# A change to a kernel

A Trainium2 kernel in Tile. Each change is traced through the code before it is run; then its result is given, and at the end why.

## The inputs

From the reference program:

~~~python
D_MODEL = 1024
BATCH = 1
SEQ = 512
DEPTH = 1
N_MEM = 256
NSA_WIDTH = D_MODEL // 2
HG_WIDTH = D_MODEL - NSA_WIDTH
NSA_HEAD_DIM = 64
NSA_HEADS = NSA_WIDTH // NSA_HEAD_DIM
NSA_KV_GROUPS = 2
NSA_HPG = NSA_HEADS // NSA_KV_GROUPS
CMP_BLOCK = 32
CMP_STRIDE = 16
CMP_HIDDEN = 256
SEL_BLOCK = 64
SEL_TOP_N = 16
WINDOW = 512
Q_BLOCK = 128
FORCE_BONUS = 1.0e4
HG_KEY_DIM = 128
HG_VAL_DIM = 128
HG_HEADS = HG_WIDTH // HG_VAL_DIM
HG_CHUNK = 64
XA_HEADS = 4
XA_HEAD_DIM = D_MODEL // XA_HEADS
MOE_GROUPS = 4
MOE_EXPERTS_PER_GROUP = 8
MOE_N_EXPERTS = MOE_GROUPS * MOE_EXPERTS_PER_GROUP
MOE_TOP_K = 2
MOE_D_FF = 512
MOE_BLOCK = 128
DEEPNORM_ALPHA = (2.0 * DEPTH) ** 0.25
DEEPNORM_BETA = (8.0 * DEPTH) ** -0.25
LN_EPS = 1e-5
RMS_EPS = 1e-6
NEG_INF = -1e30
NSA_Q_COLS = NSA_HEADS * NSA_HEAD_DIM
NSA_KV_COLS = NSA_KV_GROUPS * NSA_HEAD_DIM
NSA_GATE_COLS = NSA_HEADS * 3
HG_QF_COLS = HG_HEADS * HG_KEY_DIM
HG_IV_COLS = HG_HEADS * HG_VAL_DIM
~~~

The reference program's inputs, by name, type and shape:

~~~text
x: float32 [1, 512, 1024]
mem: float32 [1, 256, 1024]
w_in: float32 [1, 1024, 3352]
cmp_pe_k: float32 [1, 32, 64]
cmp_pe_v: float32 [1, 32, 64]
cmp_w1_k: float32 [1, 2048, 256]
cmp_w2_k: float32 [1, 256, 64]
cmp_w1_v: float32 [1, 2048, 256]
cmp_w2_v: float32 [1, 256, 64]
nsa_norm_g: float32 [1, 512]
hg_lb_logits: float32 [2, 512]
hg_norm_g: float32 [1, 128]
w_out: float32 [1, 1024, 1024]
ln1_g: float32 [1, 1024]
ln1_b: float32 [1, 1024]
xa_wq: float32 [1, 1024, 1024]
xa_wk: float32 [1, 1024, 1024]
xa_wv: float32 [1, 1024, 1024]
xa_wo: float32 [1, 1024, 1024]
ln2_g: float32 [1, 1024]
ln2_b: float32 [1, 1024]
moe_w_group: float32 [1, 1024, 4]
moe_b_group: float32 [1, 4]
moe_w_expert: float32 [1, 1024, 32]
moe_b_expert: float32 [1, 32]
moe_w_gate: float32 [1, 32, 1024, 512]
moe_w_up: float32 [1, 32, 1024, 512]
moe_w_down: float32 [1, 32, 512, 1024]
ln3_g: float32 [1, 1024]
ln3_b: float32 [1, 1024]
~~~

## The kernel

This version passes the check below. Parts that the changes do not touch are left out, as marked.

~~~python
from contextlib import ExitStack
from itertools import zip_longest
import numpy as np
import concourse.bacc as bacc
import concourse.bass as bass
import concourse.tile as tile
from concourse import mybir
from concourse.bass_utils import run_bass_kernel_spmd
F32 = mybir.dt.float32
F32R = mybir.dt.float32r
BF16 = mybir.dt.bfloat16
I32 = mybir.dt.int32
U8 = mybir.dt.uint8
AF = mybir.ActivationFunctionType
OP = mybir.AluOpType
AX = mybir.AxisListType
P = 128
S = 512
D = 1024
NT = S // P
KD = D // P
NEG = -1e30
ALPHA = 2.0 ** 0.25
LN_EPS = 1e-5
RMS_EPS = 1e-6
NE = 32
SLOTS = 2 * S
FF = 512
RING_A, RING_B, RING_C = 7, 12, 1
EARLY, FILLS = 5, (1, 1, 1, 2)
NOWHERE = 65536.0
FITS = "an expert has at most 512 tokens"
def body(ctx, tc, A, out):
    nc = tc.nc
    V, SC, PO, PE, SP = nc.vector, nc.scalar, nc.gpsimd, nc.tensor, nc.sync
    const = ctx.enter_context(tc.tile_pool(name="const", bufs=1))
    lnp = ctx.enter_context(tc.tile_pool(name="lnp", bufs=4))
    cP = ctx.enter_context(ExitStack())
    psum = cP.enter_context(tc.tile_pool(name="psum", bufs=1, space=bass.MemoryType.PSUM))
    cA = ctx.enter_context(ExitStack())
    cna = cA.enter_context(tc.tile_pool(name="cna", bufs=1))
    soft = cA.enter_context(tc.tile_pool(name="soft", bufs=2))
    strm = cA.enter_context(tc.tile_pool(name="strm", bufs=3))
    one = cA.enter_context(tc.tile_pool(name="one", bufs=1))
    res = cA.enter_context(tc.tile_pool(name="res", bufs=1))
    cR = ctx.enter_context(ExitStack())
    two = cR.enter_context(tc.tile_pool(name="two", bufs=1, side="right"))
    def slot(tag, name, shape, dt=F32):
        pool = res if tag[0] == "x" else one if tag[0] == "r" else two
        return pool.tile([P] + list(shape), dt, name=name, tag=tag)
    BANKS = {"ps": 4, "pj": 2, "ph": 2}
    turn = [0]
    def bank(name, tag=None):
        if tag is None:
            tag = ("ps", "pj", "ps", "ph", "ps", "pj", "ps", "ph")[turn[0] % 8]
            turn[0] += 1
        return psum.tile([P, 512], F32, name=name, tag=tag, bufs=BANKS[tag])
    def f(ap):
        return ap.bitcast(F32)
    def mm(o, l, r, start, stop):
        PE.matmul(o, l, r, start=start, stop=stop, skip_group_check=True)
    def mm3(o, lh, ll, rh, rl, start, stop):
        mm(o, lh, rh, start, False)
        mm(o, lh, rl, False, False)
        mm(o, ll, rh, False, stop)
    def parts(hi, lo, src, scale=None):
        if scale is None:
            SC.copy(hi, src)
            V.tensor_tensor(lo, src, f(hi), OP.subtract)
        else:
            SC.activation(hi, src, AF.Copy, scale=scale)
            V.scalar_tensor_tensor(lo, src, scale, f(hi), op0=OP.mult, op1=OP.subtract)
    SC.preload_act_table_set("natural_log_exp_and_others")
    xn = [slot(f"r{a}", f"xn{a}", [2, D]) for a in range(2)]
    for i in range(NT):
        (SP if i % 2 == 0 else SC).dma_start(xn[i // 2][:, i % 2, :], A["x"][0, i * P:(i + 1) * P, :])
    jmp = soft.tile([P, P], F32, name="jmp", tag="Pt")
    PO.iota(jmp, pattern=[[1, P]], base=0, channel_multiplier=-1, allow_small_or_imprecise_dtypes=True)
    ident = const.tile([P, P], F32, name="ident")
    V.tensor_scalar(ident, jmp, 0.0, None, op0=OP.is_equal)
    identb = cna.tile([P, P], BF16, name="identb")
    V.tensor_scalar(identb, jmp, 0.0, None, op0=OP.is_equal)
    maskb = cna.tile([P, P], BF16, name="maskb")
    V.tensor_scalar(maskb, jmp, 0.0, NEG, op0=OP.is_gt, op1=OP.mult)
    before = const.tile([P, P], BF16, name="before")
    V.tensor_scalar(before, jmp, 0.0, None, op0=OP.is_gt)
    ones = cna.tile([P, P], F32, name="ones")
    PO.memset(ones, 1.0)
    epsr = const.tile([P, 2], F32, name="epsr")
    PO.memset(epsr[:, 0:1], RMS_EPS)
    PO.memset(epsr[:, 1:2], LN_EPS)
    sm = soft.tile([48, P], F32, name="sm", tag="Pt")
    PO.memset(sm, 0.0)
    SP.dma_start(sm[0:8, :], A["hg_lb_logits"].rearrange("r (h k) -> (r h) k", k=P))
    SP.dma_start(sm[8:12, :], A["nsa_norm_g"].rearrange("o (c p) -> (o c) p", p=P))
    SP.dma_start(sm[12:13, :], A["hg_norm_g"])
    SP.dma_start(sm[16:32, :], A["cmp_pe_k"][0].rearrange("(j r) d -> j (r d)", r=2))
    SP.dma_start(sm[32:48, :], A["cmp_pe_v"][0].rearrange("(j r) d -> j (r d)", r=2))
    win = A["w_in"][0]
    def stream(todo, look=2, place={}, halves=None, in_order=0, on_dve=0):
        halves = halves or [(n, a) for n in range(len(todo)) for a in range(2)]
        raws = {}
        for n in range(len(halves) + look):
            if n < len(halves):
                t, a = halves[n]
                w = sum(s.shape[1] for s in todo[t])
                raw = cna.tile([P, 4, w], F32, name="raw", tag="raw", bufs=3)
# ... lines 108 to 112 left out
            if n >= look:
# ... lines 114 to 116 left out
                else:
                    hl = strm.tile([P, 2, 4, raw.shape[2]], F32R, name="hl", tag="hl", bufs=3)
# ... lines 119 to 123 left out
    def proj_parts(ws, rhs, outs):
        for a in range(2):
            w = next(ws)
            for c, o in enumerate(outs):
                cs = slice(c * P, (c + 1) * P)
                for k in range(4):
                    n = 4 * a + k
                    mm3(o, w[:, 0, k, cs], w[:, 1, k, cs], rhs(0, n), rhs(1, n), n == 0, n == KD - 1)
                yield
    def proj_T(ws, rhs, outs):
        for _ in proj_parts(ws, rhs, outs):
            pass
    def proj_N(ws, lhs, outs, ends=None):
        for a in range(2):
            w = next(ws)
            for i, o in enumerate(outs):
                for k in range(4):
                    n = 4 * a + k
                    mm3(o, lhs(0, n, i), lhs(1, n, i), w[:, 0, k, :], w[:, 1, k, :], n == 0 and i % 2 == 0, n == KD - 1)
                if a == 1 and ends:
                    ends(i)
    def halves_of_banks(name, n, tag=None):
        bs = [bank(name, tag) for _ in range(n // 2)]
        return bs, [bs[i // 2][:, (i % 2) * 256:(i % 2) * 256 + 256] for i in range(n)]
    def cols(c, n):
        return win[:, c:c + n]
    c0 = 1304
    CF, CQ, CI, CG = c0 + 512, c0, c0 + 1024, c0 + 1536
# ... lines 152 to 157 left out
    for i in range(NT):
        for a in range(2):
            ps = bank("pst")
            for k in range(4):
                PE.transpose(ps[:, k * P:(k + 1) * P], xn[i // 2][:, i % 2, (4 * a + k) * P:(4 * a + k + 1) * P], ident)
            ts = slice(i * P, (i + 1) * P)
            parts(xT[0][a][:, :, ts], xT[1][a][:, :, ts], ps.rearrange("p (k t) -> p k t", t=P))
    def x_rhs(r, n):
        return xT[r][n // 4][:, n % 4, :]
    def x_lhs(r, n, i):
        return xT[r][n // 4][:, n % 4, i * P:(i + 1) * P]
    CT = slot("r3", "CT", [2, 2, S])
    pk = [bank("psc") for _ in range(2)]
# ... lines 171 to 176 left out
    KK = [slot(f"k{s}", f"KK{s}", [2, 2, S], F32R) for s in range(2)]
# ... lines 178 to 187 left out
    smT = cna.tile([P, 48], F32, name="smT")
# ... lines 189 to 191 left out
    lbt = cna.tile([P, 4, 4], F32, name="lbt")
# ... lines 193 to 199 left out
    lb = cna.tile([P, 2, 4], F32, name="lb")
    V.tensor_tensor(lb[:, 0, :], lbt[:, 1, :], lbt[:, 3, :], OP.mult)
    V.tensor_scalar(lb[:, 1, :], lb[:, 0, :], -1.0, 1.0, op0=OP.mult, op1=OP.add)
    lm = cna.tile([P, 8, P], U8, name="lm")
    xor = soft.tile([P, 2, P], I32, name="xor", tag="PT", bufs=3)
# ... lines 205 to 207 left out
    xf = soft.tile([P, 2, P], F32, name="xf", tag="PT", bufs=3)
# ... lines 209 to 215 left out
    QS = [slot(f"q{a}", f"QS{a}", [4, S], F32R) for a in range(2)]
# ... lines 217 to 229 left out
    VN = slot("r5", "VN", [2, NT * 256])
    CMs = VN[:, 1].rearrange("p (a c) -> p a c", a=2)
    VN = VN[:, 0].rearrange("p (i c) -> p i c", c=256)
# ... lines 233 to 238 left out
    gT = soft.tile([24, S], F32, name="gT", tag="Pt")
# ... lines 240 to 243 left out
    G = cna.tile([P, NT, 24], F32, name="G")
# ... lines 245 to 271 left out
    hid = soft.tile([P, 2, 256], F32, name="hid", tag="PT", bufs=3)
# ... lines 273 to 283 left out
    for c in range(2):
        PE.transpose(ps[:, c * P:(c + 1) * P], hid[:, c * P:(c + 1) * P], ident)
    hT = spare[:, 256:512].rearrange("p (c t) -> p c t", t=P)
    V.tensor_copy(hT, ps[:, 0:256].rearrange("p (c t) -> p c t", t=P))
    hv = spare[:, 512:1024].rearrange("p (g c r n) -> p g c r n", g=2, c=2, n=32)
    for g in range(2):
        V.tensor_copy(hv[:, g], hT[:, :, 64 + 32 * g:96 + 32 * g].unsqueeze(2).to_broadcast([P, 2, 4, 32]))
    ps = bank("pskc", "ph")
    for c in range(2):
        mm(ps[:, 0:64], w2[0][:, c, :], hT[:, c, 0:64], c == 0, c == 1)
    KC = slot("r2", "KC", [2, 8, P], F32R)
    PO.memset(f(KC), 0.0)
# ... lines 296 to 299 left out
    VC = cna.tile([P, 2, 2, P], F32, name="VC")
# ... lines 301 to 313 left out
    CC = slot("r3", "CC", [2, 2, S])
# ... lines 315 to 321 left out
    for i in range(NT):
# ... lines 323 to 326 left out
        st = soft.tile([P, 3, 8], F32, name="sct")
# ... lines 328 to 344 left out
    ON = slot("x1", "ON", [4, S])
    def nsa_pair(hp, fill=None):
        g = hp // 2
        oT = bank("oT", "ps")
        PTs = {}
        for b in range(2):
            for r in range(2):
                h = 2 * hp + r
                Pt = soft.tile([P, 1280], F32, name="Pt")
                st = soft.tile([P, 3, 4], F32, name="st")
# ... lines 355 to 373 left out
                PT = soft.tile([P, 1280], F32, name="PT", bufs=3)
# ... lines 375 to 387 left out
            for j in range(NT):
                for r in range(2):
                    n = (NT - j) * P
                    mm(oT[r * 64:(r + 1) * 64, j * P:S], VN[:, j, b * P + g * 64:b * P + g * 64 + 64],
                       PTs[r][:, offt[j]:offt[j] + n], b == 0 and j == 0, False)
        mm(oT, VC[:, g, hp % 2, :], PcT[:, g, :], False, True)
        SC.copy(ON[:, hp, :], oT)
    Q0 = slot("x0", "Q0", [4, S])
    F_ = slot("r0", "F", [4, S])
    K_ = slot("r1", "K", [4, S])
    def hgrn_f():
        for c in range(2):
            pf = [bank("psf", "pj") for _ in range(2)]
            proj_T(ws, x_rhs, pf)
            hs = slice(2 * c, 2 * c + 2)
            for n in range(2):
                V.tensor_scalar(K_[:, 2 * c + n, :], pf[n], -43.0, None, op0=OP.max)
            SC.activation(K_[:, hs], K_[:, hs], AF.Exp, scale=-1.0)
            SC.activation(K_[:, hs], K_[:, hs], AF.Ln, bias=1.0)
            SC.activation(K_[:, hs], K_[:, hs], AF.Exp, scale=-1.0)
            for n in range(2):
                h = 2 * c + n
# ... lines 410 to 412 left out
    def hgrn_q():
        for c in range(2):
            pf = [bank("psq", "pj") for _ in range(2)]
            proj_T(ws, x_rhs, pf)
            for n in range(2):
                SC.copy(Q0[:, 2 * c + n], pf[n])
    HI = slot("r4", "HI", [NT, 512])
    def hgrn_i():
        for c in range(2):
            bs, os_ = halves_of_banks("psi", NT, "pj")
            proj_N(ws, x_lhs, os_)
            for n in range(2):
                SC.copy(HI[:, 2 * n:2 * n + 2, c * 256:(c + 1) * 256], bs[n].rearrange("p (i c) -> p i c", c=256))
    KL = K_
    OH = Q0
    def hgrn_head(h):
        ATT = cna.tile([P, 1280], F32, name="ATT", bufs=2)
        AD = ATT[:, 0:S].rearrange("p (a t) -> p a t", t=P)
        PO.memset(AD, 0.0)
        def level_out(n, lhs, rhs):
            ps = bank("psl", "ph")
            for a in range(4):
                ts = slice(a * P, (a + 1) * P)
                mm(ps[:, ts], lhs[:, ts], rhs[:, ts], a == 0, a == 3)
            V.copy_predicated(AD, lm[:, n, :].unsqueeze(1).to_broadcast([P, 4, P]),
                              ps.rearrange("p (a t) -> p a t", t=P))
        qu, kl, cm = QU[:, h], KL[:, h], F_[:, h]
        CM = CMs[:, h % 2]
# ... lines 441 to 454 left out
        QK = soft.tile([P, 3, P], F32, name="QK", tag="Pt")
# ... lines 456 to 476 left out
    QU = slot("r2", "QU", [4, S])
    def nsa(hp):
        for _ in nsa_pair(hp):
            pass
    def hgrn(*heads):
        for _ in zip_longest(*[hgrn_head(h) for h in heads]):
            pass
# ... lines 484 to 491 left out
    HG = slot("q0", "HG", [4, S])
    SG = slot("t3", "SG", [4, S])
    def gates():
        for c in range(2):
            pf = [bank("psgt", "pj") for _ in range(2)]
            yield from proj_parts(ws, x_rhs, pf)
            for n in range(2):
                V.tensor_copy(HG[:, 2 * c + n, :], pf[n])
# ... lines 500 to 503 left out
    def rms(rr, pr, n):
        SC.activation(rr, pr, AF.Ln, scale=1.0 / n, bias=epsr[:, 0:1])
        SC.activation(rr, rr, AF.Exp, scale=-0.5)
    SQ = slot("r1", "SQ", [4, S])
    RR = slot("r4", "RR", [4, S])
# ... lines 509 to 514 left out
    HH, HL, NH = (slot(f"t{r}", f"mix{r}", [4, S], F32R) for r in range(3))
    NL = slot("q1", "NL", [4, S], F32R)
    def wcols(nm):
        return [[A[nm][0][:, c * 256:(c + 1) * 256]] for c in range(4)]
    def gated():
        for h in range(0, 4, 2):
            hs = slice(h, h + 2)
            V.tensor_scalar(SG[:, hs], HG[:, hs], -43.0, None, op0=OP.max)
            SC.activation(SG[:, hs], SG[:, hs], AF.Exp, scale=-1.0)
            SC.activation(SG[:, hs], SG[:, hs], AF.Ln, bias=1.0)
            SC.activation(SG[:, hs], SG[:, hs], AF.Exp, scale=-1.0)
            V.tensor_tensor(SG[:, hs], SG[:, hs], HG[:, hs], OP.mult)
            V.tensor_tensor(OH[:, hs], OH[:, hs], SG[:, hs], OP.mult)
            SC.copy(HH[:, hs], OH[:, hs])
            V.tensor_tensor(HL[:, hs], OH[:, hs], f(HH[:, hs]), OP.subtract)
    wo_ = stream(wcols("w_out"), halves=[(0, 1), (1, 1), (0, 0), (1, 0), (2, 1), (2, 0), (3, 1), (3, 0)])
    om = {}
    def out_half(c, hi, lo, first, ends=None):
        w = next(wo_)
        if first:
            om[c] = halves_of_banks("psm", NT, ("pj", "ph", None, None)[c])[1]
        for i, o in enumerate(om[c]):
            ts = slice(i * P, (i + 1) * P)
            for k in range(4):
                mm3(o, hi[:, k, ts], lo[:, k, ts], w[:, 0, k, :], w[:, 1, k, :], first and k == 0 and i % 2 == 0,
                    not first and k == 3)
            if ends:
                ends(i)
            yield
    def fills():
        n = 0
        for _ in fill:
            n += 1
            yield
        gated()
        for _ in ws:
            pass
        for c in range(2):
            yield from out_half(c, HH, HL, True)
    fl = fills()
    def steps():
        for n in FILLS:
            for _ in range(n):
                next(fl)
            yield
# ... lines 560 to 564 left out
    for c in range(4):
        sq = soft.tile([P, S], F32, name="sq", tag="PT", bufs=3)
# ... lines 567 to 571 left out
    rr = soft.tile([P, S], F32, name="rr", tag="PT", bufs=3)
# ... lines 573 to 577 left out
    def bcast_rows(t, names):
        for n, nm in enumerate(names):
            SP.dma_start(t[:, n, :], A[nm].to_broadcast([P, D]))
        return t
    stats = {}
    def statistics(xs, i, c, key, n):
        if (key, i) not in stats:
            stats[key, i] = lnp.tile([P, 4, 6], F32, name="bst")[:, 0:n, :]
        V.bn_stats(stats[key, i][:, c, :], xs)
    def residual(xs, ps, i, c, key):
        V.scalar_tensor_tensor(xs, xs, ALPHA, ps, op0=OP.mult, op1=OP.add)
        statistics(xs, i, c, key, 4)
    def moments(i, key):
        ag = lnp.tile([P, 4], F32, name="bag")
        mean, rs = ag[:, 0:1], ag[:, 2:3]
        V.bn_aggr(ag[:, 0:2], stats[key, i].rearrange("p a b -> p (a b)"))
        V.tensor_scalar(mean, mean, -1.0, None, op0=OP.mult)
        SC.activation(rs, ag[:, 1:2], AF.Ln, bias=epsr[:, 1:2])
        SC.activation(rs, rs, AF.Exp, scale=-0.5)
        return mean, rs
    def normalise(xt, mean, rs, gb):
        V.scalar_tensor_tensor(xt, xt, mean, gb[:, 0, :], op0=OP.add, op1=OP.mult)
        V.scalar_tensor_tensor(xt, xt, rs, gb[:, 1, :], op0=OP.mult, op1=OP.add)
# ... lines 601 to 604 left out
    def tok(x, i):
        return x[i // 2][:, i % 2, :]
    for c, half in ((0, 0), (1, 0), (2, 1), (2, 0), (3, 1), (3, 0)):
        cs = slice(c * 256, (c + 1) * 256)
# ... lines 609 to 616 left out
    for m in range(2):
        SP.dma_start(mn[:, m, :], A["mem"][0, m * P:(m + 1) * P, :])
    mT = [slot(f"r{4 + r}", f"mT{r}", [KD, 256], F32R) for r in range(2)]
    for m in range(2):
        for a in range(2):
            ps = bank("psmt")
            for k in range(4):
                PE.transpose(ps[:, k * P:(k + 1) * P], mn[:, m, (4 * a + k) * P:(4 * a + k + 1) * P], ident)
            ks, ts = slice(4 * a, 4 * a + 4), slice(m * P, (m + 1) * P)
            parts(mT[0][:, ks, ts], mT[1][:, ks, ts], ps.rearrange("p (k t) -> p k t", t=P))
    XV = [slot(f"r{r}", f"XV{r}", [2, D], F32R) for r in range(2)]
    ws = stream(wcols("xa_wv") + wcols("xa_wk") + wcols("xa_wq"))
# ... lines 629 to 634 left out
    for i in range(NT):
        for a in range(2):
            ps = bank("pst")
            for k in range(4):
                PE.transpose(ps[:, k * P:(k + 1) * P], tok(x1, i)[:, (4 * a + k) * P:(4 * a + k + 1) * P], ident)
            ts = slice(i * P, (i + 1) * P)
            parts(x1T[0][a][:, :, ts], x1T[1][a][:, :, ts], ps.rearrange("p (k t) -> p k t", t=P))
    XK = [slot(f"k{r}", f"XK{r}", [KD, 256], F32R) for r in range(2)]
    for c in range(4):
# ... lines 644 to 647 left out
    XO = []
    for h in range(4):
        XQ = slot(f"q{h % 2}", "XQ", [2, 2, S], F32R)
# ... lines 651 to 654 left out
        Px = soft.tile([P, 1280], F32, name="Px", tag="Pt")[:, 0:1024].rearrange("p (i m) -> p i m", m=256)
        st = soft.tile([P, 3, 4], F32, name="st")
        for i in range(NT):
            ps = bank("psxs", "ps")
            for kk in range(2):
                n = 2 * h + kk
                ts = slice(i * P, (i + 1) * P)
                mm3(ps[:, 0:256], XQ[:, 0, kk, ts], XQ[:, 1, kk, ts], XK[0][:, n, :], XK[1][:, n, :], kk == 0, kk == 1)
            V.tensor_reduce(st[:, 0, i:i + 1], ps[:, 0:256], AX.X, OP.max, negate=True)
            SC.activation(Px[:, i, :], ps[:, 0:256], AF.Exp, bias=st[:, 0, i:i + 1], accum_out=st[:, 1, i:i + 1])
        V.reciprocal(st[:, 2, :], st[:, 1, :])
        V.tensor_tensor(Px, Px, st[:, 2, :].unsqueeze(2).to_broadcast([P, NT, 256]), OP.mult)
        PXT = [soft.tile([P, 1280], F32R, name=f"PXT{r}", tag="PT", bufs=3)[:, 0:1024].rearrange("p (m t) -> p m t", t=S)
# ... lines 668 to 686 left out
    W = {}
    ringA = ctx.enter_context(tc.tile_pool(name="ringA", bufs=1, side="right", reuse_waits="tile"))
    ring = [(ringA, n) for n in range(RING_A)]
    cT = ctx.enter_context(ExitStack())
    rt = cT.enter_context(tc.tile_pool(name="rt", bufs=1, side="right", reuse_waits="tile"))
    cL = ctx.enter_context(ExitStack())
    late = cL.enter_context(tc.tile_pool(name="late", bufs=1, side="right", reuse_waits="tile"))
    sent = [0]
    def next_place(shape, name):
        pool, place = ring.pop(0)
        ring.append((pool, place))
        sent[0] += 1
        return pool.tile([P] + shape, F32, name=name, tag=f"w{place}")
    def pump(n=6):
        for e, kind, hf in wsrc[sent[0]:sent[0] + n]:
            t = next_place([2, D] if kind == "d" else [4, FF], f"w{kind}")
            if kind == "d":
                src = A["moe_w_down"][0, e, hf * 256:(hf + 1) * 256, :]
            else:
                src = A["moe_w_gate" if kind == "g" else "moe_w_up"][0, e, hf * 512:(hf + 1) * 512, :]
            SP.dma_start(t, src.rearrange("(p k) c -> p k c", p=P))
            W[e, kind, hf] = t
    def more(ctx, name, places):
        pool = ctx.enter_context(tc.tile_pool(name=name, bufs=1, reuse_waits="tile"))
        ring[:0] = [(pool, len(ring) + n) for n in range(places)]
        pump(places)
    scratch = late.tile([P, 1012], F32, name="scratch")
# ... lines 714 to 719 left out
    gbt = late.tile([P, 4, P], F32, name="gbt", tag="x2T", bufs=2)[0:16, 0, :]
# ... lines 721 to 734 left out
    onesb = rt.tile([P, P], BF16, name="onesb")
# ... lines 736 to 740 left out
    def o_lhs(r, n, i):
        return XO[n // 2][:, r, n % 2, i * P:(i + 1) * P]
    for c in range(2):
        bs, os_ = halves_of_banks("psm", NT)
# ... lines 745 to 747 left out
    for _ in ws:
        pass
    pump(RING_A)
    x2d = ctx.enter_context(tc.tile_pool(name="x2d", bufs=1, space=bass.MemoryType.DRAM)).tile([S, D], F32, name="x2d")
    pslg = bank("pslg", "ph")
    def logits(i, a):
        xt = late.tile([P, 4, P], F32, name="x2T", bufs=2)
        ps = bank("psxt", "pj")
        for k in range(4):
            PE.transpose(ps[:, k * P:(k + 1) * P], tok(x2, i)[:, (4 * a + k) * P:(4 * a + k + 1) * P], ident)
        SC.copy(xt, ps.rearrange("p (k t) -> p k t", t=P))
        for k in range(4):
            mm(pslg[:, i * 36:i * 36 + 36], xt[:, k, :], wr[:, 4 * a + k, :], a == 0 and i == 0 and k == 0, a == 1 and k == 3)
    for i in range(NT):
        logits(i, 0)
    for i in range(NT):
        ps = bank("psm", "ps")
        for c in range(2):
            for k in range(KD):
                w = w4[2 * c + k // 4]
                mm3(ps[:, c * 256:(c + 1) * 256], o_lhs(0, k, i), o_lhs(1, k, i), w[:, 0, k % 4, :], w[:, 1, k % 4, :],
                    c == 0 and k == 0, c == 1 and k == KD - 1)
        for c in range(2):
            residual(tok(x2, i)[:, (2 + c) * 256:(3 + c) * 256], ps[:, c * 256:(c + 1) * 256], i, 2 + c, 2)
# ... lines 772 to 783 left out
class Router:
    def __init__(self, nc, pool, scratch):
        self.nc = nc
        used = [0]
        def t(n, shape, dt=F32):
            return pool.tile([P] + shape, dt, name=n, bufs=1)
        def s(n):
            used[0] += n
            return scratch[:, used[0] - n:used[0]]
        self.io = s(32)
        nc.gpsimd.iota(self.io, pattern=[[1, 32]], base=0, channel_multiplier=0, allow_small_or_imprecise_dtypes=True)
        self.ion = {}
        for n in (4, 32):
            self.ion[n] = s(n)
            nc.vector.tensor_scalar(self.ion[n], self.io[:, 0:n], -float(n), None, op0=OP.add)
        self.ohg = s(4 * NT).rearrange("p (i n) -> p i n", n=4)
        self.em, self.tmp = (s(32 * NT).rearrange("p (i n) -> p i n", n=32) for _ in range(2))
        self.idx = s(NT)
        self.lg = t("lg", [NT, 36])
        self.oh = t("oh", [2, NT, 32])
        self.asg = t("asg", [NT, 32], BF16)
        self.gm, self.m1, self.m2 = (t(n, [NT]) for n in ("gm", "m1", "m2"))
    def __call__(self, i0, i1):
        V, s, k = self.nc.vector, slice(i0, i1), i1 - i0
        def bc(ap, n):
            return ap[:, s].unsqueeze(2).to_broadcast([P, k, n])
        def row(ap, n):
            return ap.unsqueeze(1).to_broadcast([P, k, n])
        def first(vals, mx, n, oh):
            t = self.tmp[:, s, 0:n]
            V.tensor_tensor(t, vals, bc(mx, n), OP.is_equal)
            V.scalar_tensor_tensor(t, t, -float(n), row(self.io[:, 0:n], n), op0=OP.mult, op1=OP.add)
            V.tensor_reduce(self.idx[:, s], t, AX.X, OP.min)
            V.tensor_tensor(oh[:, s], row(self.ion[n], n), bc(self.idx, n), OP.is_equal)
        gl, el, em = self.lg[:, s, 0:4], self.lg[:, s, 4:36], self.em[:, s]
        V.tensor_reduce(self.gm[:, s], gl, AX.X, OP.max)
# ... lines 820 to 823 left out
        V.tensor_reduce(self.m1[:, s], em, AX.X, OP.max)
        oh1, oh2 = self.oh[:, 0], self.oh[:, 1]
        first(em, self.m1, 32, oh1)
        V.scalar_tensor_tensor(em, oh1[:, s], 3.0 * NEG, em, op0=OP.mult, op1=OP.add)
# ... lines 828 to 830 left out
def moe(ctx, tc, A, out, x2, x2d, env):
    nc = tc.nc
    V, SC, PO, PE, SP = nc.vector, nc.scalar, nc.gpsimd, nc.tensor, nc.sync
    bank, ident, before, onesb, f = (env[k] for k in ("bank", "ident", "before", "onesb", "f"))
    tok, mm, pump, W, route, epsr = (env[k] for k in ("tok", "mm", "pump", "W", "route", "epsr"))
    env["more"](ctx, "ringB", RING_B)
    mc = ctx.enter_context(tc.tile_pool(name="mc", bufs=1, reuse_waits="tile"))
    regs = mc.tile([1, NE], I32, name="regs")
    weight = mc.tile([P, 2, NT], F32, name="weight")
    first_x, first_y = (mc.tile([P, NE // 2], I32, name=f"first_{n}") for n in "xy")
    later_x, later_y = (mc.tile([P, 4, NE], I32, name=f"later_{n}") for n in "xy")
    ms = ctx.enter_context(tc.tile_pool(name="ms", bufs=1, reuse_waits="tile"))
    cG = ExitStack()
    gp = cG.enter_context(tc.tile_pool(name="gp", bufs=1, reuse_waits="tile"))
    def iota(name, shape, pattern, multiplier, dt=F32, base=0):
        t = gp.tile([P] + shape, dt, name=name)
        PO.iota(t, pattern=pattern, base=base, channel_multiplier=multiplier, allow_small_or_imprecise_dtypes=True)
        return t
    J = 2 * NT
    sl = iota("sl", [64], [[1, 64]], 0)
    sl2 = iota("sl2", [512], [[1, 512]], 0, base=64)
    own = iota("own", [1], [[0, 1]], 1)
    own2 = iota("own2", [4], [[P, 4]], 1, base=64)
    tid = gp.tile([P, J, 2], BF16, name="tid")
    PO.iota(tid[:, :, 0], pattern=[[0, J]], base=0, channel_multiplier=1, allow_small_or_imprecise_dtypes=True)
    PO.iota(tid[:, :, 1], pattern=[[P, J]], base=0, channel_multiplier=0, allow_small_or_imprecise_dtypes=True)
    V.tensor_scalar(own[64:P], own[64:P], -64.0, None, op0=OP.add)
    oh, asg = route.oh, route.asg
    ohp = oh.rearrange("p n i e -> p (n i) e")
    psr = bank("psr", "ph")
    for i in range(NT):
        o = psr[:, i * 32:(i + 1) * 32]
        for j in range(i):
            mm(o, onesb, asg[:, j, :], False, False)
        mm(o, before, asg[:, i, :], i == 0, False)
    for j in range(NT):
        mm(psr[:, 128:160], onesb, asg[:, j, :], False, j == NT - 1)
    pairs = gp.tile([P, J, 2, NE], BF16, name="pairs")
    V.tensor_tensor(pairs, ohp.unsqueeze(2).to_broadcast([P, J, 2, NE]), tid.unsqueeze(3).to_broadcast([P, J, 2, NE]), OP.mult)
    pos = gp.tile([P, 2, NT, 32], F32, name="pos")
    d = gp.tile([P, J], F32, name="d")
    V.tensor_tensor(pos, oh, psr[:, 0:128].rearrange("p (i e) -> p i e", e=32).unsqueeze(1).to_broadcast([P, 2, NT, 32]), OP.mult)
    V.tensor_reduce(d, pos.rearrange("p n i e -> p (n i) e"), AX.X, OP.add)
    at = gp.tile([P, J, 64], BF16, name="at")
    V.tensor_tensor(at, sl.unsqueeze(1).to_broadcast([P, J, 64]), d.unsqueeze(2).to_broadcast([P, J, 64]), OP.is_equal)
    ps = bank("psid", "ph")
    for j in range(J):
        for q in range(2):
            mm(ps[q * 64:q * 64 + 64, 0:32], at[:, j], pairs[:, j, :, q:NE:2], j == 0, j == J - 1)
    cnt = gp.tile([P, NE], F32, name="cnt")
    V.tensor_copy(cnt, psr[:, 128:160])
    def numbers_of(lo, hi, none, x, y, shape, name):
        t = gp.tile([P] + shape, F32, name=f"{name}t")
        h = gp.tile([P] + shape, F32, name=f"{name}h")
        V.tensor_scalar(h, hi, float(S), -float(S), op0=OP.is_ge, op1=OP.mult)
        V.tensor_tensor(t, none, lo, OP.add)
        V.tensor_tensor(t, t, hi, OP.add)
        V.tensor_tensor(x, t, h, OP.add)
        V.tensor_copy(y, t)
    none = gp.tile([P, NE // 2], F32, name="none")
    for q in range(2):
        r = slice(q * 64, q * 64 + 64)
        V.tensor_scalar(none[r], cnt[r, q:NE:2], own[r], NOWHERE, op0=OP.is_le, op1=OP.mult)
    numbers_of(ps[:, 0:16], ps[:, 16:32], none, first_x, first_y, [NE // 2], "f")
    steps = iota("steps", [5], [[P, 5]], 0, base=-64)
    V.memset(steps[:, 0:1], 128.0)
    nb = gp.tile([1, NE, 5], F32, name="nb")
    V.tensor_tensor(nb, cnt[0:1].unsqueeze(2).to_broadcast([1, NE, 5]), steps[0:1].unsqueeze(1).to_broadcast([1, NE, 5]), OP.is_gt)
    nbs = gp.tile([1, NE], F32, name="nbs")
    V.tensor_reduce(nbs, nb, AX.X, OP.add)
    V.tensor_copy(regs, nbs)
    def mark_later_slots():
        marks = []
        for n, tag in ((4, "ox"), (2, "oh"), (2, "oT")):
            t = ms.tile([P, n, 512], BF16, name="marks", tag=tag)
            for k in range(n):
                V.tensor_scalar(t[:, k], sl2, d[:, len(marks):len(marks) + 1], None, op0=OP.is_equal)
                marks.append(t[:, k])
        return marks
    def later_slots(marks):
        ps = bank("psl", "o")
        for j in range(J):
            for c in range(4):
                mm(ps[:, c * 64:c * 64 + 64], marks[j][:, c * P:(c + 1) * P], pairs[:, j].rearrange("p v e -> p (v e)"),
                   j == 0 and c == 0, j == J - 1)
        ps = ps[:, 0:256].rearrange("p (c v e) -> p c v e", v=2, e=NE)
        none = gp.tile([P, 4, NE], F32, name="none2")
        for c in range(4):
            V.tensor_scalar(none[:, c], cnt, own2[:, c:c + 1], NOWHERE, op0=OP.is_le, op1=OP.mult)
        numbers_of(ps[:, :, 0], ps[:, :, 1], none, later_x, later_y, [4, NE], "l")
    def bc(ap, n):
        return ap.unsqueeze(2).to_broadcast([P, NT, n])
    def weights_of_tokens():
        gs, gw, ex = (gp.tile([P, NT], F32, name=f"r{n}") for n in range(3))
        w1, w2 = weight[:, 0], weight[:, 1]
        gl = route.lg[:, :, 0:4]
        V.tensor_tensor(gl, gl, bc(route.gm, 4), OP.subtract)
        SC.activation(gl, gl, AF.Exp)
        V.tensor_reduce(gs, gl, AX.X, OP.add)
        V.reciprocal(gw, gs)
        V.tensor_tensor(ex, route.m2, route.m1, OP.subtract)
        SC.activation(ex, ex, AF.Exp)
        V.tensor_scalar(w1, ex, 1.0, None, op0=OP.add)
        V.reciprocal(w1, w1)
        V.tensor_tensor(w1, w1, gw, OP.mult)
        V.tensor_tensor(w2, w1, ex, OP.mult)
    weights_of_tokens()
    env["cP"].close()
    banks = ctx.enter_context(tc.tile_pool(name="banks", bufs=1, space=bass.MemoryType.PSUM, reuse_waits="tile"))
    def bank(name, tag):
        return banks.tile([P, 512], F32, name=name, tag=tag)
    yd = ctx.enter_context(tc.tile_pool(name="yd", bufs=1, space=bass.MemoryType.DRAM)).tile([2 * S, D], F32, name="yd")
    scattered = []
    def scatter(Y, idx):
        t = PO.indirect_dma_start(out=yd, out_offset=bass.IndirectOffsetOnAxis(ap=idx, axis=0), in_=Y, in_offset=None,
                                  bounds_check=2 * S - 1, oob_is_err=False)
        for o in scattered:
            tc.declare_no_dep(t.ins, o, reason="rows of other slots")
        scattered.append(t.ins)
    def fetch(rows, idx):
        PO.indirect_dma_start(out=rows, out_offset=None, in_=x2d, in_offset=bass.IndirectOffsetOnAxis(ap=idx, axis=0),
                              bounds_check=S - 1, oob_is_err=False)
    def turned(xT, rows, copies, tags):
        for a in range(2):
            ps = bank("psgt", tags[a])
            for k in range(4):
                PE.transpose(ps[:, k * P:(k + 1) * P], rows[:, a * 512 + k:(a + 1) * 512:4], ident)
            copies[a](xT[:, 4 * a:4 * a + 4, :], ps.rearrange("p (k t) -> p k t", t=P))
    def gate_up(ps, x, e, steps):
        for k in steps:
            for q in range(2):
                mm(ps[q * 64:q * 64 + 64, :], x[:, k, :], W[e, "ug"[q], k // 4][:, k % 4, :], k == 0, k == KD - 1)
    def hidden(ps, hs):
        SC.activation(hs, ps[64:128, :], AF.Silu)
        V.tensor_tensor(hs, hs, ps[0:64, :], OP.mult)
    def turn(hs, hT):
        pt = bank("psht", "h")
        for c in range(4):
            PE.transpose(pt[:, c * 64:(c + 1) * 64], hs[:, c // 2 * 256 + c % 2:(c // 2 + 1) * 256:2], ident[0:64, 0:64])
        V.tensor_copy(hT, pt[:, 0:256])
    def down(ps, hT, e, Y):
        for c in range(4):
            for q in range(2):
                mm(ps[q * 64:q * 64 + 64, :], hT[:, c * 64:(c + 1) * 64],
                   W[e, "d", c // 2][:, c % 2, q * 512:q * 512 + 512], c == 0, c == 3)
        for q in range(2):
            SC.copy(Y[:, q * 512:q * 512 + 512], ps[q * 64:q * 64 + 64, :])
    class Expert:
        def __init__(self, e):
            self.e, self.c, self.r = e, e // 2, slice(e % 2 * 64, e % 2 * 64 + 64)
            self.x = xT[self.c][:, :, self.r]
            if e % 2 == 0:
                Ys[self.c] = ms.tile([P, D], F32, name="Y", bufs=2)
        def gate_up(self, steps):
            if steps[0] == 0:
                self.ps = bank("psgu", f"g{self.e % 2}")
            gate_up(self.ps, self.x, self.e, steps)
            if steps[-1] == KD - 1:
                hidden(self.ps, hs)
        def turn(self):
            turn(hs, hT)
        def down(self):
            down(bank("psy", f"y{self.e % 2}"), hT, self.e, Ys[self.c][self.r])
        def send(self):
            if self.e % 2:
                scatter(Ys[self.c], first_y[:, self.c:self.c + 1])
    def block64(e, rows, tiles, idx):
        xe, hs, hT = tiles[0][:, :, 0:64], tiles[1][0:64], tiles[2][:, 0:256]
        tags = "o", f"y{e % 2}"
        for a in range(2):
            ps = bank("psgt", tags[a])
            for k in range(4):
                PE.transpose(ps[:, k * 64:(k + 1) * 64], rows[0:64, a * 512 + k:(a + 1) * 512:4], ident[0:64, 0:64])
            (SC.copy if a else V.tensor_copy)(xe[:, 4 * a:4 * a + 4, :], ps[:, 0:256].rearrange("p (k t) -> p k t", t=64))
        ps = bank("psg", "o")
        gate_up(ps, xe, e, range(KD))
        hidden(ps, hs)
        turn(hs, hT)
        down(bank("psy", tags[1]), hT, e, rows[0:64])
        scatter(rows, idx)
    def block128(e, rows, tiles, idx):
        xe, hs, hT = tiles
        tags = "o", f"y{e % 2}"
        turned(xe, rows, (V.tensor_copy, SC.copy), tags)
        ps = {}
        for kind, tag in zip("gu", tags):
            ps[kind] = bank(f"ps{kind}", tag)
            for k in range(KD):
                mm(ps[kind], xe[:, k, :], W[e, kind, k // 4][:, k % 4, :], k == 0, k == KD - 1)
            if kind == "g":
                SC.activation(hs, ps["g"], AF.Silu)
        V.tensor_tensor(hs, hs, ps["u"], OP.mult)
        pt = bank("psht", "h")
        for c in range(4):
            PE.transpose(pt[:, c * P:(c + 1) * P], hs[:, c // 2 * 256 + c % 2:(c // 2 + 1) * 256:2], ident)
        V.tensor_copy(hT, pt)
        for h in range(2):
            ps = bank("psy", tags[h])
            hh = slice(h * 512, h * 512 + 512)
            for c in range(4):
                mm(ps, hT[:, c * P:(c + 1) * P], W[e, "d", c // 2][:, c % 2, hh], c == 0, c == 3)
            (V.tensor_copy if h else SC.copy)(rows[:, hh], ps)
        scatter(rows, idx)
    def later_blocks(e, n, rows):
        def tiles():
            return [ms.tile([P] + c, F32, name=t) for t, c in (("ox", [KD, P]), ("oh", [512]), ("oT", [512]))]
        with tc.If(n > 0, label=f"later{e}"):
            with tc.If(n > 1) as more:
                ts = tiles()
                block128(e, rows, ts, later_y[:, 0, e:e + 1])
                with tc.If(n > 2):
                    with tc.For_i(2, n) as c:
                        c = nc.s_assert_within(c - 1, 1, 3, skip_runtime_bounds_check_because=FITS)
                        idx = ms.tile([P, 2], I32, name="oi")
                        for m, t in enumerate((later_x, later_y)):
                            V.tensor_copy(idx[:, m:m + 1], t[:, bass.ds(c, 1), e:e + 1].rearrange("p c e -> p (c e)"))
                        fetch(rows, idx[:, 0:1])
                        block128(e, rows, ts, idx[:, 1:2])
            with more.Else():
                block64(e, rows, tiles(), later_y[:, 0, e:e + 1])
    def number(e):
        return nc.values_load(regs[0:1, e:e + 1], min_val=0, max_val=5, skip_runtime_bounds_check_because=FITS)
    xr, xT, Ys = {}, {}, {}
    def fetch_pair(c):
        xr[c] = ms.tile([P, D], F32, name="xr", bufs=2)
        if c < 2:
            PO.memset(xr[c], 0.0)
        fetch(xr[c], first_x[:, c:c + 1])
    def turn_pair(c):
        xT[c] = ms.tile([P, KD, P], F32, name="xT", bufs=2)
        turned(xT[c], xr[c], (V.tensor_copy, SC.copy), ("t0", "t1"))
    def step(now, last):
        now.gate_up((0, 1))
        last and last.turn()
        now.gate_up((2, 3))
        last and last.down()
        now.gate_up((4, 5, 6, 7))
    with tc.manual_schedule(engines={mybir.EngineType.PE, mybir.EngineType.DVE, mybir.EngineType.Activation, mybir.EngineType.Pool}):
        hs = ms.tile([64, 512], F32, name="hs")
        hT = ms.tile([P, 256], F32, name="hT")
        rows = ms.tile([P, D], F32, name="xo")
        fetch_pair(0)
        fetch_pair(1)
        for t in (hs, rows):
            PO.memset(t, 0.0)
        turn_pair(0)
        marks = mark_later_slots()
        last = None
        for e in range(NE):
            now = Expert(e)
            n = number(e)
            if e > 0:
                fetch(rows, later_x[:, 0, e:e + 1])
            if e % 2 and e < NE - 1:
                turn_pair(e // 2 + 1)
                if e < NE - 3:
                    fetch_pair(e // 2 + 2)
            tc.mark_branch_hint_location(f"later{e}", "LikelyTaken", engines=[mybir.EngineType.PE])
            step(now, last)
            if last:
                last.send()
                pump(2)
            else:
                later_slots(marks)
                fetch(rows, later_x[:, 0, 0:1])
                cG.close()
                env["cT"].close()
                env["more"](ctx, "ringC", RING_C)
            later_blocks(e, n, rows)
            pump(4)
            last = now
    place = env["next_place"]
    x3 = [place([2, D], "x3") for _ in range(2)]
    gb3 = place([2, D], "gb3")
    g3, b3 = gb3[:, 0, :], gb3[:, 1, :]
    line = place([2, D], "line")[0:1]
    one = place([P], "one")[0:1]
    root = ms.tile([P, 1], F32, name="root")
    for n, nm in enumerate(("ln3_g", "ln3_b")):
        SP.dma_start(line[:, n, :], A[nm])
    for i in range(NT - 1):
        SP.dma_start(tok(x3, i), x2d[i * P:(i + 1) * P, :])
    V.memset(one, 1.0)
    def last_down():
        last.turn()
        last.down()
        last.send()
        behind = tc.keep_in_program_order
        behind(PO.dma_start(tok(x3, NT - 1), x2d[(NT - 1) * P:NT * P, :]))
        behind(SC.activation(root, epsr[:, 1:2], AF.Sqrt))
        for n in range(2):
            for h in range(2):
                ps = bank("psgb3", f"g{h}")
                hh = slice(h * 512, h * 512 + 512)
                behind(PE.matmul(ps, one, line[:, n, hh], start=True, stop=True))
                behind(V.tensor_copy(gb3[:, n, hh], ps))
        for i in range(NT):
            behind(SC.activation(tok(x3, i), tok(x3, i), AF.Copy, scale=ALPHA))
    last_down()
    yg = [place([2, D], "yg") for _ in range(NT)]
    for i in range(NT):
        for n in range(2):
            (SP, SC)[n].dma_start(yg[i][:, n, :], yd[n * S + i * P:n * S + (i + 1) * P, :])
    for i in range(NT):
        xt = tok(x3, i)
        st = ms.tile([P, 4], F32, name="st", bufs=4)
        mean, rs, shift = st[:, 0:1], st[:, 1:2], st[:, 2:3]
        V.scalar_tensor_tensor(xt, yg[i][:, 0, :], weight[:, 0, i:i + 1], xt, op0=OP.mult, op1=OP.add)
        V.scalar_tensor_tensor(xt, yg[i][:, 1, :], weight[:, 1, i:i + 1], xt, op0=OP.mult, op1=OP.add, accum_out=mean)
        V.tensor_scalar(mean, mean, -1.0 / D, None, op0=OP.mult)
        SC.activation(yg[i][:, 0, :], xt, AF.Square, bias=mean, accum_out=rs)
        SC.activation(rs, rs, AF.Sqrt, scale=1.0 / D, bias=epsr[:, 1:2])
        if i < 2:
            V.reciprocal(rs, rs)
            V.tensor_tensor(shift, mean, rs, OP.mult)
            SC.activation(xt, xt, AF.Identity, scale=rs, bias=shift)
            PO.tensor_tensor(xt, xt, g3, OP.mult)
# ... lines 1148 to 1160 left out
ARGS = ["x", "mem", "w_in", "cmp_pe_k", "cmp_pe_v", "cmp_w1_k", "cmp_w2_k", "cmp_w1_v", "cmp_w2_v", "nsa_norm_g",
# ... lines 1162 to 1164 left out
def build(nc, shapes):
    aps = {n: nc.dram_tensor(f"in_{n}_dram", shapes[n], F32, kind="ExternalInput").ap() for n in ARGS}
    o = nc.dram_tensor("out_0_dram", (1, S, D), F32, kind="ExternalOutput").ap()
    with tile.TileContext(nc) as tc, ExitStack() as ctx:
        pass
        body(ctx, tc, aps, o)
def kernel(**inputs):
    arrays = {n: np.ascontiguousarray(inputs[n]) for n in ARGS}
    nc = bacc.Bacc("TRN2", target_bir_lowering=False, num_devices=1)
    build(nc, {n: a.shape for n, a in arrays.items()})
    r = run_bass_kernel_spmd(nc, [{f"in_{n}_dram": a for n, a in arrays.items()}], core_ids=[0])
    return r.results[0]["out_0_dram"]
~~~

## The check

Each version is built for the chip and then run in the instruction-level simulator with its race detector on. The run must end, and the outputs must be finite and agree with the reference within bounds. A version can fail by a data race, a semaphore race, a deadlock, NaN or inf, wrong values, a read of memory that it has not written, or a refusal by the build. The simulator fills memory that was never written with NaN and refuses most reads of bytes that still belong to an earlier tile. Tile gives a tile its slot at its first write; tiles of one tag take their slots in the order in which the code first writes them, while other ready work may be reordered; a deadlock over slots is found when the kernel is built.

## Change 1, to the kernel above

~~~diff
--- before.py
+++ after.py
@@ -26,7 +26,7 @@
 NE = 32
 SLOTS = 2 * S
 FF = 512
-RING_A, RING_B, RING_C = 7, 12, 1
+RING_A, RING_B, RING_C = 7, 12, 3
 EARLY, FILLS = 5, (1, 1, 1, 2)
 NOWHERE = 65536.0
 FITS = "an expert has at most 512 tokens"
@@ -901,7 +901,7 @@
     V.tensor_copy(regs, nbs)
     def mark_later_slots():
         marks = []
-        for n, tag in ((4, "ox"), (2, "oh"), (2, "oT")):
+        for n, tag in ((4, "ox"), (4, "Y")):
             t = ms.tile([P, n, 512], BF16, name="marks", tag=tag)
             for k in range(n):
                 V.tensor_scalar(t[:, k], sl2, d[:, len(marks):len(marks) + 1], None, op0=OP.is_equal)
@@ -979,8 +979,6 @@
         def __init__(self, e):
             self.e, self.c, self.r = e, e // 2, slice(e % 2 * 64, e % 2 * 64 + 64)
             self.x = xT[self.c][:, :, self.r]
-            if e % 2 == 0:
-                Ys[self.c] = ms.tile([P, D], F32, name="Y", bufs=2)
         def gate_up(self, steps):
             if steps[0] == 0:
                 self.ps = bank("psgu", f"g{self.e % 2}")
@@ -990,12 +988,14 @@
         def turn(self):
             turn(hs, hT)
         def down(self):
+            if self.e % 2 == 0:
+                Ys[self.c] = ms.tile([P, D], F32, name="Y")
             down(bank("psy", f"y{self.e % 2}"), hT, self.e, Ys[self.c][self.r])
         def send(self):
             if self.e % 2:
                 scatter(Ys[self.c], first_y[:, self.c:self.c + 1])
     def block64(e, rows, tiles, idx):
-        xe, hs, hT = tiles[0][:, :, 0:64], tiles[1][0:64], tiles[2][:, 0:256]
+        xe, hs = tiles[0][:, :, 0:64], tiles[1][0:64]
         tags = "o", f"y{e % 2}"
         for a in range(2):
             ps = bank("psgt", tags[a])
@@ -1005,11 +1005,12 @@
         ps = bank("psg", "o")
         gate_up(ps, xe, e, range(KD))
         hidden(ps, hs)
+        hT = ms.tile([P, 256], F32, name="oT", tag="ox")
         turn(hs, hT)
         down(bank("psy", tags[1]), hT, e, rows[0:64])
         scatter(rows, idx)
     def block128(e, rows, tiles, idx):
-        xe, hs, hT = tiles
+        xe, hs = tiles
         tags = "o", f"y{e % 2}"
         turned(xe, rows, (V.tensor_copy, SC.copy), tags)
         ps = {}
@@ -1023,6 +1024,7 @@
         pt = bank("psht", "h")
         for c in range(4):
             PE.transpose(pt[:, c * P:(c + 1) * P], hs[:, c // 2 * 256 + c % 2:(c // 2 + 1) * 256:2], ident)
+        hT = ms.tile([P, 512], F32, name="oT", tag="ox")
         V.tensor_copy(hT, pt)
         for h in range(2):
             ps = bank("psy", tags[h])
@@ -1033,11 +1035,10 @@
         scatter(rows, idx)
     def later_blocks(e, n, rows):
         def tiles():
-            return [ms.tile([P] + c, F32, name=t) for t, c in (("ox", [KD, P]), ("oh", [512]), ("oT", [512]))]
+            return [ms.tile([P] + c, F32, name=t) for t, c in (("ox", [KD, P]), ("oh", [512]))]
         with tc.If(n > 0, label=f"later{e}"):
             with tc.If(n > 1) as more:
-                ts = tiles()
-                block128(e, rows, ts, later_y[:, 0, e:e + 1])
+                block128(e, rows, tiles(), later_y[:, 0, e:e + 1])
                 with tc.If(n > 2):
                     with tc.For_i(2, n) as c:
                         c = nc.s_assert_within(c - 1, 1, 3, skip_runtime_bounds_check_because=FITS)
@@ -1045,15 +1046,15 @@
                         for m, t in enumerate((later_x, later_y)):
                             V.tensor_copy(idx[:, m:m + 1], t[:, bass.ds(c, 1), e:e + 1].rearrange("p c e -> p (c e)"))
                         fetch(rows, idx[:, 0:1])
-                        block128(e, rows, ts, idx[:, 1:2])
+                        block128(e, rows, tiles(), idx[:, 1:2])
             with more.Else():
                 block64(e, rows, tiles(), later_y[:, 0, e:e + 1])
     def number(e):
         return nc.values_load(regs[0:1, e:e + 1], min_val=0, max_val=5, skip_runtime_bounds_check_because=FITS)
     xr, xT, Ys = {}, {}, {}
     def fetch_pair(c):
-        xr[c] = ms.tile([P, D], F32, name="xr", bufs=2)
-        if c < 2:
+        xr[c] = ms.tile([P, D], F32, name="xr")
+        if c == 0:
             PO.memset(xr[c], 0.0)
         fetch(xr[c], first_x[:, c:c + 1])
     def turn_pair(c):
@@ -1070,10 +1071,10 @@
         hT = ms.tile([P, 256], F32, name="hT")
         rows = ms.tile([P, D], F32, name="xo")
         fetch_pair(0)
-        fetch_pair(1)
         for t in (hs, rows):
             PO.memset(t, 0.0)
         turn_pair(0)
+        fetch_pair(1)
         marks = mark_later_slots()
         last = None
         for e in range(NE):
~~~

### Trace

1. The hunks in order.
 - `RING_C` goes 1 → 3: two more ring places of `[2, D]` F32, 8192 B per partition each, in pool `ringC`.
 - `mark_later_slots`: tags change from ox/oh/oT (4+2+2 marks) to ox/Y (4+4).
 - `Expert.__init__` and `Expert.down`: the `Y` tile call moves to the even expert's `down`, and bufs go 2 → 1.
 - `block64` and `block128`: `hT` is no longer passed in; it is a new tile of tag "ox" made after the last read of `xe`.
 - `later_blocks`: `tiles()` returns two tiles, and the loop body makes its own.
 - `fetch_pair`: `xr` bufs 2 → 1, memset only for c == 0.
 - Prologue: `fetch_pair(1)` moves behind `turn_pair(0)`.

2. Marks. Eight marks are needed (J = 8), and 4+4 gives indices 0 to 7 with `d[:, len(marks):...]` matching. Each tile is 4·512·2 = 4096 B; "ox" is 8·128·4 = 4096 B and "Y" is 1024·4 = 4096 B, so neither slot grows. Their readers are the matmuls in `later_slots(marks)`, traced in trip e=0 after `step(now, None)`. The first tile of tag Y after that is made in `last.down()` in trip e=1. The first ox after that is in `later_blocks(0, ...)`, also behind `later_slots`. Were `Y` still first written in trip 0 there could be a cycle; `last and last.down()` is skipped at e=0, so there is none.

3. Y with one slot. Trip 1 runs expert 0's `down`: it makes `Ys[0]` and writes rows 0–63. Trip 2 runs expert 1's `down`, which writes rows 64–127 of `Ys[0]`; then `last.send()` scatters it. Trip 3 runs expert 2's `down`: `Ys[1]` takes the same slot, and its first ScalarE copy must wait for that scatter. Is the scatter already issued on Pool at that point? It is traced in trip 2, and nothing in front of it on Pool depends on trip 3, so the wait ends. Expert 30 makes `Ys[15]` in trip 31, and `last_down()` for 31 fills and sends it. `declare_no_dep` only separates scatter from scatter; the copy-after-scatter dependency is between ScalarE and a DMA and is kept. The cost is time only.

4. Is the name `down` inside the method still the helper? A method body does not see class names, so `down(bank(...), ...)` is the enclosing function. `Ys` is bound by `xr, xT, Ys = {}, {}, {}` before any call.

5. xr with one slot. Program order is fetch 0, turn 0, fetch 1; trip 1 is turn 1, fetch 2; trip 3 is turn 2, fetch 3; trip 27 is turn 14, fetch 15; trip 29 is turn 15 and no fetch because `e < NE - 3` fails. Each fetch follows the transposes that release the slot, so slot order has no cycle. On Pool, fetch 2 waits for PE's `turn_pair(1)` transposes, which are ahead of step 1 on PE and wait only for fetch 1, already issued on Pool. The new position of `fetch_pair(1)` suits the single slot, and it is there.

6. Are rows of `xr[1]` that the bounds check skips unwritten? Indices with NOWHERE are skipped, so those rows hold the bytes of `xr[0]`, all finite after `if c == 0: PO.memset`. Could the simulator count them as another tile's bytes? Before the change, `xr[2]` took the slot of `xr[0]` with no memset, with an identical `fetch` as its first write, and its full 128 partitions were transposed by `turned`. `xr[1]` now stands in precisely that state, on the same instruction. The stale rows give results whose `first_y` index is also out of bounds, so the scatter drops them.

7. `hT` under tag ox in `block128`. The last reads of `xe` are the "u" matmuls. `V.tensor_tensor(hs, hs, ps["u"])` follows them, then the transposes into `pt`, then `V.tensor_copy(hT, pt)`, the first write of the new tile. The slot is released by instructions the copy already depends on. `hs` is in "oh", a different slot. `block64` has the same order: `hidden`, then `turn(hs, hT)`; its `hT` is `[P, 256]`, and the copy writes all 256 columns before `down` reads them. PSUM to SBUF through VectorE is unaltered.

8. The loop. The outer `block128` leaves ox with `hT`, last read by its `down` matmuls. The loop body then writes a fresh xe, a fresh oh and a fresh hT. Is anything of the outer tiles read in the loop? No: `ts` is gone and `tiles()` is called in the body, so all of xe, hs and hT are written in each trip. On the next trip ox's xe follows hT of the trip before; the back edge is a full barrier by default. The next expert's ox comes after that. `rows` and `idx` are handled as before.

9. Ring rotation. Sent counts: 7 + 12 + 3 = 22, then 26 at the end of trip 0. The four sent there reuse the places of items 0–3, which are read in step 0 and `later_blocks(0)`, both earlier in the code. Trip 1: `pump(2)` reuses items 4–5, after `last.down()` of expert 0; `pump(4)` reuses 6–9. Reuse always lags the readers, since the reused index is sent − 22 and advances by 2 and 4 as with 20 places. (The order of `wsrc` is not printed; six items per expert is implied by 2+4.) At the end nine places are taken, those of items 170–178, which belong to experts 28 and 29, long finished.

10. Where do three places fit? `cG.close()` and `env["cT"].close()` precede `more(ctx, "ringC", ...)`. `ringC` spans the old `gp` bytes and beyond, and `reuse_waits="tile"` makes its writes wait for old readers; the last `gp` readers are in `later_slots`, already traced.

11. Bytes per partition, padded to 32.
 - const: 512 + 256 + 32 = 800. lnp: 4·96 + 4·32 = 512.
 - ringA 7·8192 = 57344. ringB 12·8192 = 98304.
 - mc: 128 + 32 + 64 + 64 + 512 + 512 = 1312.
 - ms: hs 2048, hT 1024, xo 4096, xr 4096, xT 8192, ox 4096, oh 2048, Y 4096, oi 32, root 32, st 128 = 29888.
 - ringC 3·8192 = 24576.

 Sum: 800 + 512 + 57344 + 98304 + 1312 + 29888 + 24576 = 212736. The Trainium skill's SBUF page gives 224 − 16 ≈ 208 KiB usable. The margin is about 100 B. Before the change the sum was 206592. The earlier peak, with `gp` and `rt` open, falls by 10240 B. Left-out lines could hold one more small tile in `const`, `lnp` or `ms`; none is visible, but the margin is thin.

12. Weighing. No ordering or initialisation fault was found. The riskiest new access is `xr[1]` in a reused slot without memset, closed by `turn_pair(0)` ahead of `fetch_pair(1)` and by the zero fill at c == 0. The remaining danger is a space refusal, if an unseen tile eats the last bytes. The sum landing just below the limit suggests that three places were chosen to fit. The forecast is a pass, with H as the alternative.

Verdict before the run: it passes the check (chance of passing: 76 in 100).

### Result

The version passed the check.

## Why change 1 passed

A near version deadlocked:

~~~text
DeadlockException: Deadlock detected!
Tile oT_5450 (needed by I-5451, InstTensorCopy from kernel.py::1028) is waiting for a slot of tag 'ox' of pool 'ms' (bufs=1); all of that tag's slots are held by ox_5411.
If the tiles on a line above must be live at the same time, raise bufs= for their tag or give some of them another tag.
  line 1176, in kernel: build(nc, {n: a.shape for n, a in arrays.items()})
  line 1170, in build: with tile.TileContext(nc) as tc, ExitStack() as ctx:
~~~

From that version to this one:

~~~diff
--- before.py
+++ after.py
@@ -980,6 +980,4 @@
             self.e, self.c, self.r = e, e // 2, slice(e % 2 * 64, e % 2 * 64 + 64)
             self.x = xT[self.c][:, :, self.r]
-            if e % 2 == 0:
-                Ys[self.c] = ms.tile([P, D], F32, name="Y")
         def gate_up(self, steps):
             if steps[0] == 0:
@@ -991,4 +989,6 @@
             turn(hs, hT)
         def down(self):
+            if self.e % 2 == 0:
+                Ys[self.c] = ms.tile([P, D], F32, name="Y")
             down(bank("psy", f"y{self.e % 2}"), hT, self.e, Ys[self.c][self.r])
         def send(self):
@@ -1039,6 +1039,5 @@
         with tc.If(n > 0, label=f"later{e}"):
             with tc.If(n > 1) as more:
-                ts = tiles()
-                block128(e, rows, ts, later_y[:, 0, e:e + 1])
+                block128(e, rows, tiles(), later_y[:, 0, e:e + 1])
                 with tc.If(n > 2):
                     with tc.For_i(2, n) as c:
@@ -1048,5 +1047,5 @@
                             V.tensor_copy(idx[:, m:m + 1], t[:, bass.ds(c, 1), e:e + 1].rearrange("p c e -> p (c e)"))
                         fetch(rows, idx[:, 0:1])
-                        block128(e, rows, ts, idx[:, 1:2])
+                        block128(e, rows, tiles(), idx[:, 1:2])
             with more.Else():
                 block64(e, rows, tiles(), later_y[:, 0, e:e + 1])
~~~

The tightest place is `block128`. `hT = ms.tile([P, 512], F32, name="oT", tag="ox")` takes the single slot of tag "ox" that `xe` held. That is safe if `xe` has no use after `V.tensor_copy(hT, pt)`. Inside `block128` it has none: the last reads are the "u" matmuls, which come before the multiply `V.tensor_tensor(hs, hs, ps["u"], OP.mult)`, the transposes and that copy.

The rule, from the build's message and the settled slot rule, is that a tile keeps its slot until its last access, and a later first write of the same tag, where the tag has a single slot, waits for that release. `block128(e, rows, tiles(), idx[:, 1:2])` gives each call its own `xe`, so the last access lies inside the call.

In the near version `ts = tiles()` served the outer call and the loop's call. The `xe` in `ts` was used again after the outer copy. The message fits: `oT_5450`, needed by I-5451, an InstTensorCopy, waits for "ox", held by `ox_5411`. Likely that is the outer `hT` against the shared `xe`; the message does not say which call.

Moving the `Y` call changes no slot order, since a slot is given at the first write, which is in `down` either way; that hunk alone was not run.

On a chip. No chip run of this version is shown, and a pass in the simulator leaves that open.

The trace in hindsight. Step 8 decided it: "`ts` is gone and `tiles()` is called in the body". Step 7 supplied the order inside the block.

Two side remarks are false. Step 2: "Were `Y` still first written in trip 0"; it never was, because before the change too its first write was the ScalarE copy in `down`, in trip 1. Step 5: the transposes "wait only for fetch 1"; they also need banks "t0" and "t1", freed by the copies of `turn_pair(0)`, which come earlier, so no cycle follows.

Step 11 recounts to 212736 bytes, just under about 208 KiB, and 206592 before the change. The pass settles its doubt about an unseen tile in the build. Step 9 rested on the unprinted order of `wsrc`; step 10 guessed where the pool is placed.

To carry over. When two tiles are put under one tag with a single slot, find the last access of the first tile across every caller, a later loop that receives the same tile included. It must be able to come before the first write of the second.
